# A change to a kernel

A Trainium2 kernel in Tile. Each change is traced through the code before it is run; then its result is given, and at the end why.

## The inputs

From the reference program:

~~~python
D_MODEL = 1024
BATCH = 1
SEQ = 512
DEPTH = 2
GRID_W = 64
CTX_LEN = 256
N_MIXERS = 2
N_HEADS = 16
HEAD_DIM = D_MODEL // N_HEADS
NA_KH = 8
NA_KW = 16
NA_QCB = NA_KW
NA_KCB = 2 * NA_KW
WA_KV_HEADS = 4
WA_GROUPS = N_HEADS // WA_KV_HEADS
WA_WINDOW = 128
WA_BLOCK = 128
D_FF = 2816
FFN_RES = 0.5
ROPE_BASE = 10000.0
N_MOD = 9
ALPHA = (2 * DEPTH) ** 0.25
BETA = (8 * DEPTH) ** -0.25
LN_EPS = 1e-5
NEG_INF = -1e30
N_NA_LAYERS = (DEPTH + 1) // 2
N_WA_LAYERS = DEPTH // 2
kernel_name = "hybrid_natten_swa_macaron_deepnorm"
_drawn_inputs = setup_inputs
def setup_inputs(seed: int = 0) -> dict:
    key = jax.random.key(seed)
    ks = jax.random.split(key, 16)
    f32 = jnp.float32
    dq = N_HEADS * HEAD_DIM
    dkv = WA_KV_HEADS * HEAD_DIM
    def nrm(k, shape, s):
        return jax.random.normal(k, shape, f32) * s
    return {
        "x": nrm(ks[0], (BATCH, SEQ, D_MODEL), 1.0),
        "c": nrm(ks[1], (BATCH, D_MODEL), 1.0),
        "ctx": nrm(ks[2], (BATCH, CTX_LEN, D_MODEL), 1.0),
        "c_ctx": nrm(ks[3], (D_MODEL,), 1.0),
        "w_mod": nrm(ks[4], (DEPTH, D_MODEL, N_MOD * D_MODEL), 0.5 * D_MODEL ** -0.5),
        "b_mod": nrm(ks[5], (DEPTH, N_MOD * D_MODEL), 0.02),
        "ln_g": 1.0 + nrm(ks[6], (DEPTH, 3, D_MODEL), 0.02),
        "ln_b": nrm(ks[7], (DEPTH, 3, D_MODEL), 0.02),
        "ffn_w_in": nrm(ks[8], (DEPTH, 2, D_MODEL, 2 * D_FF), D_MODEL ** -0.5),
        "ffn_w_out": nrm(ks[9], (DEPTH, 2, D_FF, D_MODEL), BETA * D_FF ** -0.5),
        "na_w_qkv": nrm(ks[10], (N_NA_LAYERS, D_MODEL, 3 * dq), D_MODEL ** -0.5),
        "na_w_o": nrm(ks[11], (N_NA_LAYERS, dq, D_MODEL), BETA * dq ** -0.5),
        "na_rpb": nrm(ks[12], (N_NA_LAYERS, N_HEADS, 2 * NA_KH - 1, 2 * NA_KW - 1), 0.1),
        "wa_w_qkv": nrm(ks[13], (N_WA_LAYERS, D_MODEL, dq + 2 * dkv), D_MODEL ** -0.5),
        "wa_w_o": nrm(ks[14], (N_WA_LAYERS, dq, D_MODEL), BETA * dq ** -0.5),
        "wa_sinks": nrm(ks[15], (N_WA_LAYERS, N_HEADS), 0.5),
    }
def setup_inputs(seed=0):
    import zlib
    import numpy as np
    out = dict(_drawn_inputs(seed))
    spreads = {}
    factors = {'ctx': 165.672, 'b_mod': 8.0, 'na_rpb': 58.878, 'wa_sinks': 178.929, 'c_ctx': 3.771}
    for name, (base, spread) in spreads.items():
        noise = np.random.default_rng([zlib.crc32(name.encode()), seed]).standard_normal(out[name].shape)
        drawn = base * np.exp(spread * noise) if base else spread * noise
        out[name] = __import__('jax').numpy.asarray(drawn.astype(out[name].dtype))
    for name, factor in factors.items():
        out[name] = (out[name] * factor).astype(out[name].dtype)
    return out
~~~

## The kernel

This version passes the check below. Parts that the changes do not touch are left out, as marked.

~~~python
import math
from contextlib import ExitStack
import concourse.bass as bass
import concourse.tile as tile
from concourse import mybir
from concourse._compat import with_exitstack
F32 = mybir.dt.float32
F32R = mybir.dt.float32r
BF16 = mybir.dt.bfloat16
I32 = mybir.dt.int32
AF = mybir.ActivationFunctionType
ALU = mybir.AluOpType
AX = mybir.AxisListType
PSUM = bass.MemoryType.PSUM
DRAM = bass.MemoryType.DRAM
P = 128
D = 1024
DT = D // P
NL = 512
NC = 256
NT = NL + NC
FF = 2816
NF = FF // P
NCH = NF // 2
EPS = 1e-5
ALPHA = 4.0 ** 0.25
BIG = 1e30
NH = 16
SLABS = 12
RING = 8
RAWS = 5
RW = 63
@with_exitstack
def hybrid_kernel(ctx: ExitStack, tc: tile.TileContext, h0, cc, crow, wmod, wmodt, bmod, lnp, wst,
                  rpbp, nmask, sinks, ropec, rmat, ident, wmask, out):
    nc = tc.nc
    cp = ctx.enter_context(tc.tile_pool(name="cp", bufs=1))
    rp = ctx.enter_context(tc.tile_pool(name="rp", bufs=1))
    wp = ctx.enter_context(tc.tile_pool(name="wp", bufs=1))
    tp = ctx.enter_context(tc.tile_pool(name="tp", bufs=1))
    pp = ctx.enter_context(tc.tile_pool(name="pp", bufs=1, space=PSUM))
    dp = ctx.enter_context(tc.tile_pool(name="dp", bufs=1, space=DRAM))
    banks = {"mm": 2, "s": 2, "c": 2, "t": 1, "o": 1}
    def bank(tag, nm):
        return pp.tile([P, 512], F32, tag=tag, name=nm, bufs=banks[tag])
    def t2(nm, tag="t2"):
        return tp.tile([P, 512], F32, tag=tag, name=nm, bufs={"t2": 6, "ln": 2, "sl": 2}[tag])
    c_sb = cp.tile([P, DT, 32], F32, name="c_sb")
    nc.sync.dma_start(c_sb[:], cc[:])
    idn = cp.tile([P, P], F32, name="idn")
    nc.scalar.dma_start(idn[:], ident[:])
    sel = cp.tile([P, 2], F32, name="sel")
    nc.vector.tensor_reduce(out=sel[:], in_=idn[:].rearrange("p (j s) -> p s j", j=4)[:, 0:2, :], axis=AX.X, op=ALU.add)
    bmod_sb = cp.tile([P, 2, 72], F32, name="bmod_sb")
    nc.scalar.dma_start(bmod_sb[:], bmod[:])
    lnp_sb = cp.tile([P, 2, 6, DT], F32, name="lnp_sb")
    nmask_sb = cp.tile([P, 3, 32], F32, name="nmask_sb")
    nsink = cp.tile([P, NH], F32, name="nsink")
    rm_sb = cp.tile([P, P], F32, name="rm_sb")
    onesd = cp.tile([P, P], F32, name="onesd")
    nc.vector.memset(onesd[:], 1.0 / D)
    zero = cp.tile([P, 4], F32, name="zero")
    nc.vector.memset(zero[:], 0.0)
    mod = [cp.tile([P, 72, 2], F32, name=f"mod{i}") for i in range(2)]
    nc.vector.memset(mod[1][:], 0.0)
    nc.scalar.activation(c_sb[:], c_sb[:], AF.Silu)
    z = [rp.tile([P, NT], F32, name=f"z{d}") for d in range(DT)]
    zl = [t[:, 0:NL] for t in z]
    zspare = rp.tile([P, NL], F32, name="zspare")
    uh = [rp.tile([P, NT], F32R, name=f"uh{d}") for d in range(DT)]
    ul = [rp.tile([P, NT], F32R, name=f"ul{d}") for d in range(DT)]
    def zt(d, c0, c1):
        return zl[d][:, c0:c1] if c1 <= NL else z[d][:, c0:c1]
    wpos, loaded = [0], [None]
    def flat_or_tiles(t, src):
        return t[:] if len(src.shape) == 2 else t[:].rearrange("p (k c) -> p k c", c=P)
    def raw_quarter(src, nm):
        raw = wp.tile([P, 512], F32, tag="wr", name=f"wr{nm}", bufs=RAWS)
        loaded[0] = nc.sync.dma_start(flat_or_tiles(raw, src), src)
        return raw
    def ring_pair(nm):
        return [wp.tile([P, 512], F32R, tag=f"w{x}", name=f"w{x}{nm}", bufs=RING) for x in "hl"]
    def split_w(hi, lo, src, mem=None, eng=nc.gpsimd, y=None):
        nc.scalar.copy(hi[:], src[:])
        if mem is None:
            x = eng.tensor_tensor(out=lo[:], in0=src[:], in1=hi[:].bitcast(F32), op=ALU.subtract)
            if eng is nc.vector:
                behind(x, y)
        else:
            nc.scalar.activation(lo[:], src[:], AF.Copy, scale=-1.0)
            nc.gpsimd.dma_start(flat_or_tiles(lo, mem), mem, accum_op=ALU.add)
    ph, phase_of = {}, [None, ExitStack()]
    def phase(x):
        if phase_of[0] != x:
            phase_of[1].close()
            ph.clear()
            phase_of[0] = x
            ph[x] = phase_of[1].enter_context(tc.tile_pool(name=f"ph{x}", bufs=1, reuse_waits="tile"))
    def wunit(slabs=False, again=None, adding=False):
        i = wpos[0] if again is None else again
        if again is None:
            wpos[0] += 1
        hs, ls = [], []
        for q in range(4):
            nm = f"{i}_{q}" + ("" if again is None else "b")
            mem = wst[i, :, q * 512:(q + 1) * 512]
            raw = raw_quarter(mem, nm)
            if slabs:
                hi, lo = [ph[slabs].tile([P, 512], F32R, tag="slab", name=f"w{x}{nm}", bufs={"S": SLABS, "L": 16}[slabs])
                          for x in "hl"]
            else:
                hi, lo = ring_pair(nm)
            split_w(hi, lo, raw, mem if adding else None)
            hs.append(hi)
            ls.append(lo)
        return hs, ls
    def kw(w, k, c0, c1):
        return [t[k // 2][:, k % 2 * 256 + c0:k % 2 * 256 + c1] for t in w]
    def rw(w, i, c0, c1):
        return [t[c0 // 256][:, i * 256 + c0 % 256:i * 256 + c0 % 256 + c1 - c0] for t in w]
    last_pe, agenda = [None], {}
    def at(point):
        for f in agenda.pop(point, ()):
            f()
    def mm3(ps, a, b, first, last):
        nc.tensor.matmul(ps, a[0], b[0], start=first, stop=False)
        nc.tensor.matmul(ps, a[0], b[1], start=False, stop=False)
        last_pe[0] = nc.tensor.matmul(ps, a[1], b[0], start=False, stop=last)
    def mmk(ps, w, m0, c0, c1, k0=0):
        for k in range(DT):
            kk = (k + k0) % DT
            mm3(ps, kw(w, kk, m0, m0 + P), [t[kk][:, c0:c1] for t in (uh, ul)], k == 0, k == DT - 1)
    def gemv(layer, ch, pieces, tag):
        nm = f"{layer}_{ch}"
        ps = bank(tag, f"gm{nm}")
        kt = 0
        for t in pieces:
            for j in range(t.shape[1]):
# ... lines 139 to 141 left out
                kt += 1
        ev = t2(f"gev{nm}")
        nc.scalar.copy(ev[:], ps[:])
        pt = bank(tag, f"gt{nm}")
        for j in range(4):
            nc.tensor.matmul(pt[:, 2 * j:2 * j + 2], ev[:, j * P:(j + 1) * P], sel[:], start=True, stop=True)
        for a in range(2):
            t = ch * 2 + 8 * a if ch < 4 else ch * 4 + 2 * a
            nc.vector.tensor_tensor(out=mod[layer][:, t:t + 2, :], in0=pt[:, 4 * a:4 * a + 4].rearrange("p (t s) -> p t s", s=2),
                                    in1=bmod_sb[:, layer, t:t + 2, None].broadcast_to([P, 2, 2]), op=ALU.add)
    bg, last, last_exp, wtq = [], [None], [None], [0]
    def gemv_dve(layer, *ranges):
        def products(t, half, cb, out, junk):
            wtq[0] += 1
            nm = f"wt{layer}_{t}_{half}"
            if phase_of[0] != "T":
                w = t2(nm)
            else:
                w = zspare if wtq[0] % 4 == 0 else t2(nm, "ln") if wtq[0] % 4 == 2 else \
                    ph["T"].tile([P, 512], F32, tag="wt", name=nm, bufs=2)
            nc.sync.dma_start(w[:], wmodt[layer, t, half])
            for st in sorted(out):
                x = nc.vector.tensor_tensor_reduce(out=junk[:], in0=w[:], in1=cb[st], scale=1.0, scalar=0.0,
                                                   op0=ALU.mult, op1=ALU.add, accum_out=out[st])
                behind(x, last[0])
                yield
        def rows_of_c(t0, half, streams):
            res = {}
            for st in streams:
                res[st] = t2(f"cr{layer}_{t0}_{half}_{st}")
                nc.sync.dma_start(res[st][:], crow[st, half:half + 1, :].broadcast_to([P, 512]))
            return res
        def steps():
            junk = t2(f"jk{layer}_{ranges[0][0]}", "ln")
            legs = [(r, half) for i, r in enumerate(ranges) for half in ((0, 1), (1, 0))[i % 2]]
            cb, now, ahead = {}, None, None
            for i, ((t0, t1, streams), half) in enumerate(legs):
                if i % 2 == 0:
                    acc = tp.tile([P, 48, 2, 2], F32, tag="gacc", name=f"ga{layer}_{t0}", bufs=1)[:, 0:t1 - t0]
                if half != now:
                    raws = ahead or rows_of_c(t0, half, streams)
                    now, cb, ahead = half, {}, None
                    for st in raws:
                        cb[st] = bank("ot"[st], f"cb{layer}_{t0}_{half}_{st}")[:]
                        behind(nc.scalar.activation(cb[st], raws[st][:], AF.Silu), last_exp[0])
                for t in range(t0, t1):
                    if t == t1 - 1 and i + 1 < len(legs) and legs[i + 1][1] != now:
                        ahead = rows_of_c(legs[i + 1][0][0], legs[i + 1][1], legs[i + 1][0][2])
                    yield from products(t, half, cb, {st: acc[:, t - t0, half, st:st + 1] for st in streams}, junk)
                if i % 2:
                    n = len(streams)
                    nc.vector.tensor_tensor(out=acc[:, :, 0, 0:n], in0=acc[:, :, 0, 0:n], in1=acc[:, :, 1, 0:n], op=ALU.add)
                    nc.vector.tensor_tensor(out=mod[layer][:, t0:t1, 0:n], in0=acc[:, :, 0, 0:n],
                                            in1=bmod_sb[:, layer, t0:t1, None].broadcast_to([P, t1 - t0, n]), op=ALU.add)
        bg.append((sum(2 * len(st) * (t1 - t0) for t0, t1, st in ranges), steps()))
    pace = [0.0, 0.0]
    def tick():
        pace[1] += pace[0]
        while bg and pace[1] >= 1:
            pace[1] -= 1
            if next(bg[0][1], "end") == "end":
                bg.pop(0)
    def mvec(layer, m):
        return mod[layer][:, m * 8:m * 8 + 8, :]
    def derive(layer, ln, mlayer, m, q=None):
        nm = f"{layer}_{ln}_{mlayer}_{m}_{q}"
        sl = slice(0, DT) if q is None else slice(q * 2, q * 2 + 2)
        n = sl.stop - sl.start
        sc = cp.tile([P, n, 2], F32, name=f"sc{nm}")
# ... lines 211 to 213 left out
        bi = cp.tile([P, n, 2], F32, name=f"bi{nm}")
# ... lines 215 to 219 left out
        ag = cp.tile([P, DT], F32, name=f"ag{nm}")
        ab = cp.tile([P, DT], F32, name=f"ab{nm}")
# ... lines 222 to 224 left out
    def gate(layer, m, w):
        gt = cp.tile([P, DT, 2], F32, name=f"gt{layer}_{m}")
        nc.vector.tensor_scalar(out=gt[:], in0=mvec(layer, m), scalar1=w, scalar2=None, op0=ALU.mult)
        return gt
    def rows(t):
        return t.rearrange("p (c r) -> p r c", r=8)
    def rowm(t):
        return t.rearrange("p (r c) -> p r c", c=64)
    def mod_out(nm, d, c0, c1, st, prm, rm=False, dd=None):
# ... lines 234 to 240 left out
        elif nm == "l0_1":
            uf = gp.tile([P, 256], F32, tag="gs", name=f"uf{nm}_{d}", bufs=6)
        elif n <= 256:
            uf = ph["S"].tile([P, 256], F32, tag="v", name=f"uf{nm}_{d}", bufs=9)
# ... lines 245 to 254 left out
        return hi, nc.vector.tensor_tensor(out=lo, in0=uv, in1=uo.bitcast(F32), op=ALU.subtract)
    def keep(d, c0, c1, prm, rm=False):
        zs = zt(d, c0, c1)
        if rm:
            room = zspare[:] if d == 0 else z[d - 1][:, 0:NL]
            nc.gpsimd.tensor_scalar(out=rowm(room), in0=rows(zs), scalar1=prm[2][:, d:d + 1], scalar2=prm[3][:, d:d + 1],
                                    op0=ALU.mult, op1=ALU.add)
            zl[d] = room
        elif prm[2] is None:
            nc.gpsimd.tensor_scalar(out=zs, in0=zs, scalar1=ALPHA, scalar2=0.0, op0=ALU.mult, op1=ALU.add)
        else:
            nc.gpsimd.tensor_scalar(out=zs, in0=zs, scalar1=prm[2][:, d:d + 1], scalar2=prm[3][:, d:d + 1],
                                    op0=ALU.mult, op1=ALU.add)
    def behind(x, y):
        if y is not None and x.ins.engine == y.ins.engine:
            tc.add_manual_dep(x.ins, y.ins.name, mybir.DependencyInfo(
                mybir.DependencyClass.NoSync, mybir.DependencyReason.DATA), reason="order")
    last_rstd, hold = [None], [None]
    def add(eng, out, a, b):
        behind(eng.tensor_tensor(out=out, in0=a, in1=b, op=ALU.add), hold[0])
    def rstd(nm, ve, n, room=None):
        y, t = [tp.tile([P, 4], F32, tag=x, name=f"{x}{nm}", bufs=2)[:, :n] for x in "yt"]
        t = t if room is None else room
        nc.vector.tensor_scalar(out=y.bitcast(I32), in0=ve.bitcast(I32), scalar1=-0.5, scalar2=float(0x5F3759DF),
                                op0=ALU.mult, op1=ALU.add)
        for _ in range(3):
            nc.vector.tensor_tensor(out=t, in0=ve, in1=y, op=ALU.mult)
            nc.vector.scalar_tensor_tensor(out=t, in0=t, scalar=-0.5, in1=y, op0=ALU.mult, op1=ALU.mult)
            last_rstd[0] = nc.vector.scalar_tensor_tensor(out=y, in0=t, scalar=1.5, in1=y, op0=ALU.add, op1=ALU.mult)
        return y
    def center(d, c0, c1, pm, made=None):
        zs = zt(d, c0, c1)
        x = nc.vector.tensor_tensor(out=zs, in0=zs, in1=pm, op=ALU.subtract)
        behind(x, hold[0])
        if made is not None:
            made.append(x)
        return zs
    def total(nm, n, src, split, part):
        accs = [t2(f"{nm}_{i}")[:, :n] for i in range(2)]
        a = src(0, accs[0])
# ... lines 295 to 304 left out
    def spread(nm, y, n, tag):
        pr = bank(tag, f"pr{nm}")
        for j in range(n // P):
            x = nc.tensor.matmul(pr[:, j * P:(j + 1) * P], y[:, j:j + 1].broadcast_to([P, P]), idn[:], start=True, stop=True)
            behind(x, last_pe[0])
        return pr[:, :n], x
    def layer_norm_pe(nm, c0, c1, tags, between):
        n = c1 - c0
        nj = n // P
        pm = bank(tags[0], f"pm{nm}")[:, :n]
        for d in range(DT):
            nc.tensor.matmul(pm, onesd[:], zt(d, c0, c1), start=d == 0, stop=d == DT - 1)
        pv, made = bank(tags[1], f"pv{nm}"), []
        nc.tensor.matmul(pv[:, :nj], idn[:], zero[:, :nj], start=True, stop=False)
        for d in range(DT):
            zs = center(d, c0, c1, pm, made)
            sq = t2(f"sq{nm}_{d}", "ln")[:, :n]
            nc.scalar.activation(sq, zs, AF.Square)
            for j in range(nj):
                nc.tensor.matmul(pv[:, j:j + 1], sq[:, j * P:(j + 1) * P], onesd[:, 0:1], start=False,
                                 stop=d == DT - 1 and j == nj - 1)
        between(made[-1])
        ve = tp.tile([P, 4], F32, tag="ve", name=f"ve{nm}", bufs=2)[:, :nj]
        nc.vector.tensor_scalar(out=ve, in0=pv[:, :nj], scalar1=EPS, scalar2=None, op0=ALU.add)
        pr, _ = spread(nm, rstd(nm, ve, nj), n, tags[2])
        def norm(d):
            return nc.vector.tensor_tensor(out=zt(d, c0, c1), in0=zt(d, c0, c1), in1=pr, op=ALU.mult)
        return norm
    prev_ln, kept = [None], []
    def layer_norm(nm, c0, c1, tag, pool=False):
        n = c1 - c0
        nj = n // P
        v = {}
        def sums():
            v["bk"] = bk = bank(tag, f"pm{nm}")
            v["part"] = bk[:, 256:256 + n] if n <= 256 else bank("t", f"pp{nm}")[:]
            v["acc"] = total(f"as{nm}", n, lambda d, acc: zt(d, c0, c1), 4, v["part"])
        def mean():
            v["pm"] = v["bk"][:, 0:n]
            behind(nc.tensor.matmul(v["pm"], onesd[:], v["acc"], start=True, stop=True), last_pe[0])
        def centers():
            zs = [center(d, c0, c1, v["pm"]) for d in range(DT)]
            def square(d, acc):
                sq = acc if acc is not None else t2(f"sq{nm}_{d}", "ln")[:, :n]
                nc.scalar.activation(sq, zs[d], AF.Square)
                return sq
            if not pool:
                v["acc"] = total(f"aq{nm}", n, square, 3, v["part"])
                return
            v["acc"] = acc = t2(f"aq{nm}")[:, :n]
            for d in range(DT):
                sq = t2(f"sq{nm}_{d}", "ln")[:, :n] if d else acc
                nc.gpsimd.tensor_tensor(out=sq, in0=zs[d], in1=zs[d], op=ALU.mult)
                if d:
                    nc.gpsimd.tensor_tensor(out=acc, in0=acc, in1=sq, op=ALU.add)
        def variance():
            pv = bank(tag, f"pv{nm}")
            for j in range(nj):
                x = nc.tensor.matmul(pv[:, j:j + 1], v["acc"][:, j * P:(j + 1) * P], onesd[:, 0:1], start=True, stop=True)
                behind(x, prev_ln[0])
                behind(x, last_pe[0])
            ve = pv[:, 8:8 + nj]
            nc.vector.tensor_scalar(out=ve, in0=pv[:, :nj], scalar1=EPS, scalar2=None, op0=ALU.add)
            v["y"] = rstd(nm, ve, nj, pv[:, 16:16 + nj])
        def spreading():
            v["pr"], prev_ln[0] = spread(nm, v["y"], n, tag)
        def norm(d):
            return nc.vector.tensor_tensor(out=zt(d, c0, c1), in0=zt(d, c0, c1), in1=v["pr"], op=ALU.mult)
        return [sums, mean, centers, variance, spreading], norm
    def mods(nm, norm, c0, c1, st, prm, rm):
        done = []
        for d in range(DT):
            x = norm(d)
            if d >= 2:
                behind(x, done[d - 2][0])
            if d >= 3:
                behind(x, done[d - 3][1])
            done.append(mod_out(nm, d, c0, c1, st, prm, rm))
    def accumulate(pd, d, c0, c1, st, gt):
        last[0] = nc.vector.scalar_tensor_tensor(out=zt(d, c0, c1), in0=pd, scalar=gt[:, d, st:st + 1], in1=zt(d, c0, c1),
                                       op0=ALU.mult, op1=ALU.add)
    def ffn(nm, groups, gt, mid, post, units=(), opened={}, head=None, apart=None):
        units = list(units)
        head = head or groups
        def unit(slabs=False):
            return units.pop(0) if units else wunit(slabs)
        def av(w, f, g, gh, gl, ps=None, k0=0):
            c0, c1, st = g
            n = c1 - c0
            if ps:
                pa, pv = ps
            else:
                pa = bank("mm", f"pa{nm}_{f}_{c0}")
                mmk(pa[:, :n], w, 0, c0, c1, k0)
                at(f"pa{nm}_{f}_{c0}")
                pv = bank("c", f"pv{nm}_{f}_{c0}")
                mmk(pv[:, :n], w, P, c0, c1, k0)
                at(f"pv{nm}_{f}_{c0}")
            sl = t2(f"sl{nm}_{f}_{c0}", "sl")
            nc.scalar.activation(sl[:, :n], pa[:, :n], AF.Silu)
            last[0] = nc.vector.tensor_tensor(out=pv[:, :n], in0=pv[:, :n], in1=sl[:, :n], op=ALU.mult)
            nc.scalar.copy(gh[:, c0:c1], pv[:, :n])
            evacuated[0] = nc.vector.tensor_tensor(out=gl[:, c0:c1], in0=pv[:, :n], in1=gh[:, c0:c1].bitcast(F32), op=ALU.subtract)
        turn = [0]
        def next_bank(nm):
            turn[0] += 1
            return bank(("mm", "s", "c")[turn[0] % 3], nm)
        def down(w, ci, gs, g, spread, tags="sst"):
            c0, c1, st = g
            for d in range(DT):
                pn = f"pd{nm}_{ci}_{c0}_{d}"
                pd = (next_bank(pn) if spread else bank(tags[d % 3], pn))[:, :c1 - c0]
                for i in range(2):
                    mm3(pd, rw(w, i, d * P, (d + 1) * P), [t[:, c0:c1] for t in gs[i]], i == 0, i == 1)
                accumulate(pd, d, c0, c1, st, gts[0])
                at(pn)
                if thin[0]:
                    tick()
        gts, thin = [], [False]
        nb = groups[-1][1] // 256
        n2 = nb * P
        def half(t, h):
            return t[:, 0:nb * 256].rearrange("p (a s b) -> p s a b", s=2, b=P)[:, h]
        def as_half(t):
            return t.rearrange("p (a b) -> p a b", b=P)
        ts = [[[None, None] for _ in range(4)] for _ in range(3)]
        paced, evacuated = nb == 3, [None]
        def op(eng, out, a, b, o):
            a, b = [half(y[0], y[1]).bitcast(F32) if isinstance(y, tuple) else as_half(y) for y in (a, b)]
            x = eng.tensor_tensor(out=as_half(out), in0=a, in1=b, op=o)
            if paced:
                behind(x, last[0])
        def save(saved):
            for j in range(4):
                for x, t in enumerate((uh, ul)):
                    nc.sync.dma_start(saved[x, j].rearrange("p (a b) -> p a b", b=P), half(t[j], 1).bitcast(F32))
        def sums(j):
            x1, x2 = [bank("s", f"x{nm}_{j}_{i}")[:, 0:n2] if paced else t2(f"x{nm}_{j}_{i}")[:, 0:n2] for i in range(2)]
            x3 = t2(f"x{nm}_{j}_2")[:, 0:n2]
            k = j + 4
            op(nc.vector, x1, (uh[j], 1), (uh[j], 0), ALU.subtract)
            op(nc.vector, x1, x1, (ul[j], 1), ALU.add)
            op(nc.vector, x1, x1, (ul[j], 0), ALU.subtract)
            op(nc.gpsimd, x3, (uh[k], 1), (uh[j], 1), ALU.subtract)
            op(nc.gpsimd, x3, x3, (ul[k], 1), ALU.add)
            op(nc.gpsimd, x3, x3, (ul[j], 1), ALU.subtract)
            op(nc.vector, x2, (uh[k], 1), x1, ALU.subtract)
            op(nc.vector, x2, x2, (ul[k], 1), ALU.add)
            for i, x in enumerate((x1, x2, x3)):
                hi, lo = [ph["T"].tile([P, 384], F32R, tag=f"T{i}{j}{y}", name=f"T{nm}_{i}_{j}{y}", bufs=1)[:, 0:n2] for y in "hl"]
                nc.scalar.copy(hi, x)
                y = nc.vector.tensor_tensor(out=lo, in0=x, in1=hi.bitcast(F32), op=ALU.subtract)
                if paced:
                    behind(y, last[0])
                ts[i][j] = [as_half(hi), as_half(lo)]
        def fourth():
            for j in range(4):
                x = t2(f"x{nm}_{j}_4")[:, 0:n2]
                k = j + 4
                for i, (a, b, o) in enumerate(((ts[1][j][0], half(uh[k], 0), ALU.subtract), (ts[1][j][1], half(ul[k], 0), ALU.subtract))):
                    y = x if i == 0 else t2(f"x{nm}_{j}_5")[:, 0:n2]
                    nc.gpsimd.tensor_tensor(out=as_half(y), in0=a.bitcast(F32), in1=b.bitcast(F32), op=o)
                behind(nc.vector.tensor_tensor(out=x, in0=x, in1=y, op=ALU.add), evacuated[0])
                nc.scalar.copy(half(uh[j], 1), as_half(x))
                nc.vector.tensor_tensor(out=half(ul[j], 1), in0=as_half(x), in1=half(uh[j], 1).bitcast(F32), op=ALU.subtract)
        def restore(saved):
            for j in range(4):
                for x, t in enumerate((uh, ul)):
                    nc.sync.dma_start(half(t[j], 1).bitcast(F32), saved[x, j].rearrange("p (a b) -> p a b", b=P))
        def quarters(u):
# ... lines 475 to 477 left out
            def tt(n, a, b, o):
                t = t2(f"S{u}_{n}")
                nc.gpsimd.tensor_tensor(out=t[:], in0=a[:], in1=b[:], op=o)
                return t
            def pair(n, src):
                hi, lo = ring_pair(f"{u}_{n}")
                split_w(hi, lo, src, eng=nc.vector if nb == 2 and n in ("a11", "a12", "a22", "s3") else nc.gpsimd,
                        y=evacuated[0])
                return hi, lo
# ... lines 487 to 493 left out
        def seven(un, u, gh, gl):
# ... lines 495 to 497 left out
            def product(n, b):
                ps = next_bank(f"p{n}{un}")
                for k in range(4):
                    mm3(as_half(ps[:, 0:n2]), [t[:, k * P:(k + 1) * P] for t in w[n]], b[k], k == 0, k == 3)
                return ps[:, 0:n2]
            def op(out, x, y, o=ALU.add):
                last[0] = nc.vector.tensor_tensor(out=out, in0=x, in1=y, op=o)
            def finish(v, x, h):
                op(v, v, x, ALU.mult)
                nc.scalar.copy(half(gh, h), as_half(v))
                op(half(gl, h), as_half(v), half(gh, h).bitcast(F32), ALU.subtract)
            sa, sb = [t2(f"y{un}_{i}", "sl")[:, 0:n2] for i in range(2)]
            va, vb = [ph["T"].tile([P, 384], F32, tag=f"y{i}", name=f"y{i}{un}", bufs=2 - i)[:, 0:n2] for i in range(2)]
# ... lines 511 to 516 left out
            tick()
            if mid is not None:
                bias_rows(1)
            op(vb, product(3, ts[0]), va)
# ... lines 521 to 529 left out
            x = product(6, x4)
            op(x, va, x, ALU.subtract)
            finish(x, sa, 0)
            tick()
        if mid is not None:
            mid()
        gts.append(gt())
        late_downs, js, saved = [], [], None
        s0 = 2
        weight = [1.2 if bg and opened else 0, 0] + [1.0] * (NCH - 1 - s0) + [1.5]
        each = sum(n + 1 for n, _ in bg) / (sum(weight) - 0.1)
        def g_tiles(ci, pool=None):
            pool, tag, n = (ph["L"], "lg", 4) if pool else (gp, "gs", 6)
            return [[pool.tile([P, NT], F32R, tag=tag, name=f"g{x}{nm}_{ci}_{i}", bufs=n) for x in "hl"] for i in range(2)]
        a, b = groups
        for ci in range(s0):
            if ci == 0 and apart:
                phase("S")
            if ci:
                phase("T")
                pace[0] = each * weight[ci] / 4
            if ci == s0 - 1:
                saved = dp.tile([2, 4, P, n2], F32, name=f"sv{nm}")
                save(saved)
                js = list(range(4))
                for _ in range(1 if paced else 4):
                    sums(js.pop(0))
            thin[0] = ci == 0 and weight[0] > 0
            if thin[0]:
                pace[0] = each * weight[0] / 20
            w = [unit("S" if i == 2 and ci == 0 and apart else False) for i in range(3)]
            gs = g_tiles(ci)
            def avs(*todo):
                for g, i in todo:
                    av(w[i], f"{ci}_{i}", g, *gs[i], opened.get((i, g)) if ci == 0 else None)
                    if thin[0] or ci:
                        tick()
                    if ci == s0 - 1 and js:
                        sums(js.pop(0))
            def dn(g):
                down(w[2], f"{ci}", gs, g, thin[0] or ci > 0, "sss" if apart else "sst")
            if ci == 0 and apart:
                for g in head:
                    avs((g, 0), (g, 1))
                    dn(g)
            else:
                avs(*([(g, i) for g in head for i in range(2)] if ci == 0 else [(a, 0), (b, 0), (a, 1), (b, 1)]))
                dn(a)
                dn(b)
            thin[0] = False
            if ci == s0 - 1:
                fourth()
            if mid is not None and ci == 1:
                bias_tables()
        for ci in range(s0, NCH - 1):
            pace[0] = each * weight[ci] / 14
            gs = g_tiles(ci)
            def lagging(ci=ci, gs=gs, u=wpos[0] + 2):
                w = wunit(again=u, adding=True)
                for g in ([(0, NL, 0)] if nb == 2 else groups):
                    down(w, f"{ci}", gs, g, True)
            for i in range(2):
                seven(f"{nm}_{ci}_{i}", wpos[0] + i, *gs[i])
                if mid is not None:
                    bias_rows(1)
                while i == 0 and late_downs:
                    late_downs.pop()()
            late_downs.append(lagging)
            wpos[0] += 3
# ... lines 599 to 601 left out
        wpos[0] += 3
        gl = g_tiles("l", True)
        thin[0] = bool(bg)
        pace[0] = each * weight[-1] / 10
        ws = [wunit(again=u)]
        av(ws[0], "l_0", a, *gl[0], None, 4)
        tick()
        wd = [wunit("L", again=u - 1)]
        down(wd[0], f"{NCH - 2}", gs, a, True)
        ws.append(wunit(again=u + 1))
        av(ws[1], "l_1", a, *gl[1], None, 4)
        tick()
        if thin[0]:
            pace[0] = 1
            while bg:
                tick()
        thin[0] = False
        wd.append(wunit("L", again=u + 2))
        down(wd[1], "l", gl, a, True)
        for i in range(2):
            av(ws[i], f"l_{i}", b, *gl[i], None, 4)
        post(0)
        down(wd[0], f"{NCH - 2}", gs, b, False, "sss")
        down(wd[1], "l", gl, b, False, "sss")
        post(1)
    def wo_pairs(nm, w, os, groups, gt, tags, base=0):
        for c0, c1, st in groups:
            for d in range(DT):
                pd = bank(tags[d % len(tags)], f"po{nm}_{c0}_{d}")[:, :c1 - c0]
                for i in range(2):
                    mm3(pd, rw(w, i, d * P, (d + 1) * P), [t[:, c0 - base:c1 - base] for t in os[i]], i == 0, i == 1)
                accumulate(pd, d, c0, c1, st, gt)
                at(f"po{nm}_{c0}_{d}")
    evq, trq = [0], [0]
    def evac(out, in_):
        evq[0] += 1
        if evq[0] % 2:
            nc.scalar.copy(out, in_)
        else:
            nc.vector.tensor_copy(out, in_)
    def slab(nm):
        return ph["S"].tile([P, NT], F32R, tag="slab", name=nm, bufs=SLABS)
    LOW, HIGH = slice(0, 64), slice(64, 128)
    def stack_q(q0, q1, c0, c1, src, scale):
        for q, hi, lo in ((q0, LOW, HIGH), (q1, HIGH, LOW)):
            nc.scalar.activation(q[hi, c0:c1], src[hi, :], AF.Copy, scale=scale)
            nc.vector.scalar_tensor_tensor(out=q[lo, c0:c1], in0=src[hi, :], scalar=scale, in1=q[hi, c0:c1].bitcast(F32),
                                           op0=ALU.mult, op1=ALU.subtract)
    def stack_k(k0, k1, kl0, kl1, c0, c1, src):
        for k, kl, own, other in ((k0, kl0, LOW, HIGH), (k1, kl1, HIGH, LOW)):
            nc.scalar.copy(k[own, c0:c1], src[own, :])
            nc.scalar.copy(k[other, c0:c1], src[own, :])
            nc.vector.tensor_tensor(out=kl[own, c0:c1], in0=src[own, :], in1=k[own, c0:c1].bitcast(F32), op=ALU.subtract)
            nc.scalar.copy(kl[other, c0:c1], kl[own, c0:c1].bitcast(F32))
    def scores(ps, q, k, kl, qc, kc):
        nc.tensor.matmul(ps, q[:, qc], k[:, kc], start=True, stop=False)
        nc.tensor.matmul(ps, q[:, qc], kl[:, kc], start=False, stop=True)
    def v_tiles(nm, w, js=range(NT // P), tags=("mm",)):
        res = []
        for j in js:
            ps = bank(tags[j % len(tags)], f"v{nm}_{j}")
            for k in range(DT):
                mm3(ps[:, :256], [t[k][:, j * P:(j + 1) * P] for t in (uh, ul)], kw(w, k, 0, 256), k == 0, k == DT - 1)
            at(f"v{nm}_{j}")
            vt = vtile(f"vt{nm}_{j}")
            evac(vt[:], ps[:, :256])
            res.append(vt)
        return res
    def vtile(nm):
        return ph["S"].tile([P, 256], F32, tag="v", name=nm, bufs=9)
    def transpose(nm, p, order, tags):
        trq[0] += 1
        pt = bank(tags[trq[0] % len(tags)], f"tp{nm}")
        for j, s in enumerate(order):
            nc.tensor.transpose(pt[:, j * P:(j + 1) * P], p[:, s * P:(s + 1) * P], idn[:])
        n = len(order) * P
        evac(p[:, :n], pt[:, :n])
        return p
    def pv_mm(po, terms):
        for i, t in enumerate(terms):
            for h in range(2):
                last_pe[0] = nc.tensor.matmul(po[64 * h:64 * h + 64, :], t[h][0], t[h][1], start=i == 0, stop=i == len(terms) - 1)
    def split_o(oh, ol, po):
        nc.scalar.copy(oh, po)
        nc.vector.tensor_tensor(out=ol, in0=po, in1=oh.bitcast(F32), op=ALU.subtract)
    def scale_p(p, r):
        nc.gpsimd.tensor_scalar(out=p, in0=p, scalar1=r, scalar2=0.0, op0=ALU.mult, op1=ALU.add)
    def small(tag, nm):
        return tp.tile([P, 2], F32, tag=tag, name=nm, bufs=4)
    xd = dp.tile([NH, 8, RW, 8], F32, name="xd")
    yd = dp.tile([NH, 8, 16, RW * 8], F32, name="yd")
    def constants():
        for t, src in ((lnp_sb, lnp), (nmask_sb, nmask), (rm_sb, rmat)):
            behind(nc.sync.dma_start(t[:], src[:]), loaded[0])
        nc.sync.dma_start(nsink[:], sinks[:].broadcast_to([P, NH]))
        nc.vector.tensor_scalar(out=nsink[:], in0=nsink[:], scalar1=-1.0, scalar2=None, op0=ALU.mult)
    def bias_tables():
        for r in range(8):
            behind(nc.sync.dma_start(xd[:, r], rpbp[:, :, 7 - r:15 - r]), loaded[0])
    heads = list(range(NH))
    def bias_rows(n):
        for _ in range(min(n, len(heads))):
            h = heads.pop(0)
            behind(nc.sync.dma_start(yd[h], xd[h].rearrange("r c e -> r (c e)")[:, None, :].broadcast_to([8, 16, RW * 8])),
                   loaded[0])
    KS = [0, 64, 192, 256]
    def na_mixer(gt):
# ... lines 709 to 713 left out
            def half(pr, c0, c1, again=None):
                if ws[pr] is None or again is not None:
                    ws[pr] = wunit(again=again)
                sl = qk[pr]
                tag = "c" if qd == 0 and pr else "mm"
                ps = bank(tag, f"pq{qd}_{pr}_{c0}")[:, :c1 - c0]
                mmk(ps, ws[pr], 0, c0, c1)
                at(f"pq{qd}_{pr}_{c0}")
                stack_q(*sl[0:2], c0, c1, ps, -0.125)
                ps = bank(tag, f"pk{qd}_{pr}_{c0}")[:, :c1 - c0]
                mmk(ps, ws[pr], P, c0, c1)
                at(f"pk{qd}_{pr}_{c0}")
                stack_k(*sl[2:6], c0, c1, ps)
# ... lines 727 to 730 left out
                vt = v_tiles(f"n{qd}", wv, range(4), ("mm", "c"))
                half(0, NL, NT, i0)
                half(1, NL, NT, i0 + 1)
                vt += v_tiles(f"n{qd}", wv, range(4, 6), ("mm", "c"))
# ... lines 735 to 746 left out
        def vcols(t, pr, h):
            return t[:, pr * 128 + h * 64:pr * 128 + h * 64 + 64]
        def lat(qd, pr, st, oh, ol, cbs=range(4)):
# ... lines 750 to 752 left out
            for h in range(2):
                hh = qd * 4 + pr * 2 + h
                nb = gp.tile([P, 3, 256], F32, tag="gs", name=f"nb{hh}_{cbs[0]}", bufs=6)
# ... lines 756 to 814 left out
        def o_tiles(qd):
            return [[gp.tile([P, NT], F32R, tag="gs", name=f"o{x}{qd}_{pr}", bufs=6) for x in "hl"] for pr in range(2)]
# ... lines 817 to 829 left out
        def wo2(i):
            wo_pairs(f"n2_{i}", w2, os, g3[i:i + 1], gt, ("c", "mm") if i == 0 else ("c",))
        def wo3(i):
            wo_pairs(f"n3_{i}", w3, room[i], g3[i:i + 1], gt, ("c", "mm") if i == 0 else ("c", "s"), g3[i][0])
        def lat3(i, pr):
            lat(3, pr, st, *room[i][pr], range(2 * i, 2 * i + 2))
        def c3(pr):
            cself(3, pr, st, *room[2][pr])
# ... lines 838 to 849 left out
    mkb = cp.tile([P, 2, P], BF16, name="mkb")
    idb = cp.tile([P, P], BF16, name="idb")
    nc.vector.tensor_copy(idb[:], idn[:])
    def wa_mixer(gt):
        phase("S")
        rc = []
        for i in range(2):
            t = gp.tile([P, NL], F32, tag="gs", name=f"rc{i}", bufs=6)
# ... lines 858 to 862 left out
        def rope(nm, ps, scale):
            qe = t2(f"qe{nm}")
            nc.scalar.activation(qe[:], ps[:], AF.Copy, scale=scale)
            pr = bank("mm", f"pr{nm}")
            nc.tensor.matmul(pr[:], rm_sb[:], qe[:], start=True, stop=True)
            sn = t2(f"sn{nm}")
            nc.vector.tensor_tensor(out=sn[:], in0=pr[:], in1=rc[1][:], op=ALU.mult)
            nc.gpsimd.tensor_tensor(out=qe[:], in0=qe[:], in1=rc[0][:], op=ALU.mult)
            nc.vector.tensor_tensor(out=sn[:], in0=qe[:], in1=sn[:], op=ALU.add)
            return sn
# ... lines 873 to 881 left out
        def proj(u):
            w = wunit()
            qs = []
            for i in range(2):
                ps = bank("mm", f"wq{u}_{i}")
                mmk(ps[:], w, i * P, 0, NL)
                at(f"wq{u}_{i}")
                sl = [slab(f"wq{u}_{i}_{x}") for x in range(2)]
                stack_q(*sl, 0, NL, rope(f"q{u}_{i}", ps, -0.125), 1.0)
                qs.append(sl)
            return qs
# ... lines 893 to 897 left out
        vt += v_tiles("w", wunit(again=iv), range(4, 6), ("mm", "c"))
        def attn(s, q, oh, ol, bs=range(4), tags=("t", "mm")):
            kp = s // 4
            k = ks[kp]
            hd = kp * 8 + s % 4
            po = bank("o", f"wo{s}_{bs[0]}")
            def sink(h):
                return nsink[:, hd + 4 * h:hd + 4 * h + 1]
# ... lines 906 to 963 left out
                def vcols(t, h):
                    return t[:, (kp * 2 + h) * 64:(kp * 2 + h + 1) * 64]
# ... lines 966 to 971 left out
        def o_tiles(u):
            return [[gp.tile([P, NT], F32R, tag="gs", name=f"wo{x}{u}_{i}", bufs=6) for x in "hl"] for i in range(2)]
# ... lines 974 to 981 left out
        for gi, g in enumerate(((0, 256, 0), (256, 512, 0))):
# ... lines 983 to 989 left out
    first, opened = [], []
    def open_av():
        for f in range(2):
            opened.append([(bank("mm", f"pa0a_{f}"), bank("c", f"pv0a_{f}"))] +
                          [(bank("s", "pa0a_b"), bank("s", "pv0a_b"))] * (f == 0))
    def step_av(q, f):
        for (c0, c1, _), ps in zip(g2, opened[f]):
            for i in range(2):
                for k in (2 * q, 2 * q + 1):
                    mm3(ps[i][:, :c1 - c0], kw(first[f], k, i * P, i * P + P), [t[k][:, c0:c1] for t in (uh, ul)],
                        k == 0, k == DT - 1)
    with tc.tile_pool(name="pre", bufs=1) as fp:
        open_av()
        for q in range(4):
            pieces = []
            for i in range(2):
                t = fp.tile([P, 4, 512], F32, tag="wm", name=f"wm0_{q}_{i}", bufs=7)
# ... lines 1007 to 1026 left out
    gp = ctx.enter_context(tc.tile_pool(name="gp", bufs=1))
    ctx.callback(lambda: phase_of[1].close())
    cur = {}
    def ln(key, gi, g, layer, l, mlayer, m, tag, rm=False, held=True, pool=False):
        c0, c1, st = g
        nm = f"{key}_{gi}"
        parts, norm = layer_norm(nm, c0, c1, tag, pool)
        rm = rm and c1 <= NL
        def part(p):
            hold[0] = last_rstd[0] if held else None
            p()
        def out():
            if key not in cur:
                cur[key] = derive(layer, l, mlayer, m)
            mods(nm, norm, c0, c1, st, cur[key], rm)
        def kept():
            for d in range(DT):
                keep(d, c0, c1, cur[key], rm)
        return [lambda p=p: part(p) for p in parts] + [out, kept]
    def plan(**points):
        for p, fs in points.items():
            agenda.setdefault(p, []).extend(fs)
    fin = []
    def final(gi):
        c0, c1, st = g1[gi]
        def write(gi, norm, x=None):
            c0, c1, st = g1[gi]
            for d in range(DT):
                behind(norm(d), x)
                ot = t2(f"ot{gi}_{d}", "ln" if d < 3 else "t2")[:, :c1 - c0]
                s1, s2 = lnp_sb[:, 0, 5, d:d + 1], lnp_sb[:, 1, 5, d:d + 1]
                if gi and d % 2:
                    nc.gpsimd.tensor_scalar(out=ot, in0=zt(d, c0, c1), scalar1=s1, scalar2=s2, op0=ALU.mult, op1=ALU.add)
                else:
                    nc.scalar.activation(ot, zt(d, c0, c1), AF.Identity, scale=s1, bias=s2)
                nc.sync.dma_start(out[:, d, c0:c1], ot)
        if gi:
            write(1, layer_norm_pe("fin_1", c0, c1, ("mm", "s", "mm"), lambda x: write(0, fin[0], x)))
        else:
            parts, norm = layer_norm("fin_0", c0, c1, "o")
            for p in parts:
                hold[0] = last_rstd[0]
                p()
            fin.append(norm)
    def late_gate():
        gemv_dve(0, (16, 24, (0, 1)), (40, 72, (0, 1)), (24, 40, (0, 1)))
        for _ in range(33):
            next(bg[0][1])
        bg[0] = (bg[0][0] - 33, bg[0][1])
        constants()
    def whole(x, head):
        return lambda gi: [f() for f in (x[:6] if gi == 0 else head)]
    l0 = [ln("l0", i, g, 0, 0, 0, 3, "o") for i, g in enumerate(g2)]
    l1 = [ln("l1", i, g, 0, 1, 0, 6, ("mm", "t", "o")[i], held=False, pool=i == 0) for i, g in enumerate(g3)]
    l2 = [ln("l2", i, g, 0, 2, 1, 0, "o") for i, g in enumerate(g2)]
    l3 = [ln("l3", i, g, 1, 0, 1, 3, "o", True) for i, g in enumerate(g2)]
    l4 = [ln("l4", i, g, 1, 1, 1, 6, ("mm", "o")[i], pool=i == 0) for i, g in enumerate(g1)]
    ffn("0a", g2, lambda: gate(0, 2, 0.5), late_gate, whole(l0[0], l0[1][:1]), first,
        {(f, g): ps for f in range(2) for g, ps in zip(g2, opened[f])})
    plan(pq0_0_0=l0[1][1:3], pk0_1_0=l0[1][3:4], vn0_1=l0[1][4:6] + l0[0][6:] + l0[1][6:])
    plan(pon3_0_0_7=l1[0][:1], o3_0_2=l1[0][1:2], o3_0_3=l1[0][2:3], pon2_1_256_7=l1[0][3:4], pon2_2_512_7=l1[0][4:5],
         o3_1_3=l1[0][5:], pon3_2_512_7=l1[2][:1], pon3_1_256_5=l1[2][1:3], pon3_1_256_7=l1[1][:1])
    na_mixer(gate(0, 5, 1.0))
    gemv_dve(1, (0, 24, (0, 1)))
    plan(pv0b_0_0_0=l1[1][1:2], pa0b_0_1_0=l1[1][2:3], pv0b_0_1_0=l1[2][3:4], pd0b_0_0_4=l1[2][4:], pd0b_0_0_7=l1[1][3:4],
         pa0b_0_0_512=l1[1][4:])
    ffn("0b", g2, lambda: gate(0, 8, 0.5), None, whole(l2[0], l2[1][:1]), head=[g3[0], g3[2], g3[1]], apart=True)
    gemv_dve(1, (24, 40, (0, 1)), (40, 72, (0,)))
    plan(pa1a_0_0_0=l2[0][6:], pa1a_0_1_0=l2[1][1:3], pd1a_0_0_1=l2[1][3:4], pd1a_0_0_4=l2[1][4:])
    ffn("1a", g2, lambda: gate(1, 2, 0.5), None, whole(l3[0], l3[1][:1]), apart=True)
    plan(vw_3=l3[1][1:3], wk1=l3[1][3:4], wq0_0=l3[1][4:6] + l3[0][6:] + l3[1][6:])
    plan(wo6_2=l4[0][:1], wo6_3=l4[0][1:2], wo7_2=l4[0][2:3], pow3_1_256_2=l4[0][3:4], pow3_1_256_6=l4[0][4:6],
         pow3_1_256_7=l4[1][:1])
    wa_mixer(gate(1, 5, 1.0))
    plan(pa1b_0_0_0=l4[0][6:], pv1b_0_0_0=l4[1][1:3], pd1b_0_0_3=l4[1][3:4], pd1b_0_0_7=l4[1][4:])
    ffn("1b", g1, lambda: gate(1, 8, 0.5), None, final, apart=True)
    assert not agenda, list(agenda)
def _tokens(a):
    return a.T.reshape(DT, P, -1).transpose(1, 0, 2)
def _k_unit(w):
    return w.reshape(DT, P, 256).transpose(1, 0, 2).reshape(P, 2048)
def _r_unit(w):
    return w.reshape(2, P, 4, 256).transpose(1, 2, 0, 3).reshape(P, 2048)
# ... lines 1110 to 1127 left out
    def ffn_units(i, j):
        for ci in range(NCH):
            for q in (2 * ci, 2 * ci + 1):
                units.append(_k_unit(np.concatenate([ffn_w_in[i, j][:, q * P:(q + 1) * P],
                                                     ffn_w_in[i, j][:, FF + q * P:FF + (q + 1) * P]], 1)))
            units.append(_r_unit(ffn_w_out[i, j][2 * ci * P:2 * (ci + 1) * P]))
# ... lines 1134 to 1190 left out
_NAMES = ["h0", "cc", "crow", "wmod", "wmodt", "bmod", "lnp", "wst", "rpbp", "nmask", "sinks", "ropec", "rmat", "ident", "wmask"]
def kernel(**inputs):
# ... lines 1193 to 1200 left out
    for name in _NAMES:
        a = _np.ascontiguousarray(lay[name])
        arrays[f"in_{name}_dram"] = a
        args.append(nc.dram_tensor(f"in_{name}_dram", a.shape, _mybir.dt.from_np(a.dtype), kind="ExternalInput").ap())
    args.append(nc.dram_tensor("out_0_dram", (P, DT, NL), F32, kind="ExternalOutput").ap())
# ... lines 1206 to 1210 left out
~~~

## The check

Each version is built for the chip and then run in the instruction-level simulator with its race detector on. The run must end, and the outputs must be finite and agree with the reference within bounds. A version can fail by a data race, a semaphore race, a deadlock, NaN or inf, wrong values, a read of memory that it has not written, or a refusal by the build. The simulator fills memory that was never written with NaN and refuses most reads of bytes that still belong to an earlier tile. Tile gives a tile its slot at its first write; tiles of one tag take their slots in the order in which the code first writes them, while other ready work may be reordered; a deadlock over slots is found when the kernel is built. The race detector takes semaphore waits and drains, with what follows from them, as order. Queue order serves between TensorE's matmuls and transposes, except in the row-tile case below; on another engine it does not order a compute instruction's write after an earlier compute instruction's read, whatever the distance. It also counts as data races, when nothing orders them, two engines on one PSUM bank and 32-partition quadrant, reads included; two matmuls from different row tiles of one tiling mode into one bank and quadrant; and two Pool instructions in which different Q7 cores both read or both write the same 16 partitions, the cores being counted from each operand's start partition. A wait on an engine's compute instruction covers its earlier compute instructions. Most reads of SBUF or PSUM bytes last written under another tensor's name are refused, padding included.

## Change 1, to the kernel above

~~~diff
--- before.py
+++ after.py
@@ -119,6 +119,9 @@
     def rw(w, i, c0, c1):
         return [t[c0 // 256][:, i * 256 + c0 % 256:i * 256 + c0 % 256 + c1 - c0] for t in w]
     last_pe, agenda = [None], {}
+    def plan(more=(), **points):
+        for p, fs in list(points.items()) + list(dict(more).items()):
+            agenda.setdefault(p, []).extend(fs)
     def at(point):
         for f in agenda.pop(point, ()):
             f()
@@ -438,18 +441,20 @@
             for j in range(4):
                 for x, t in enumerate((uh, ul)):
                     nc.sync.dma_start(saved[x, j].rearrange("p (a b) -> p a b", b=P), half(t[j], 1).bitcast(F32))
-        def sums(j):
-            x1, x2 = [bank("s", f"x{nm}_{j}_{i}")[:, 0:n2] if paced else t2(f"x{nm}_{j}_{i}")[:, 0:n2] for i in range(2)]
+        def sums(j, pool=False):
+            x1, x2 = [bank("s", f"x{nm}_{j}_{i}")[:, 0:n2] if paced and not pool else t2(f"x{nm}_{j}_{i}")[:, 0:n2]
+                      for i in range(2)]
+            eng = nc.gpsimd if pool else nc.vector
             x3 = t2(f"x{nm}_{j}_2")[:, 0:n2]
             k = j + 4
-            op(nc.vector, x1, (uh[j], 1), (uh[j], 0), ALU.subtract)
-            op(nc.vector, x1, x1, (ul[j], 1), ALU.add)
-            op(nc.vector, x1, x1, (ul[j], 0), ALU.subtract)
+            op(eng, x1, (uh[j], 1), (uh[j], 0), ALU.subtract)
+            op(eng, x1, x1, (ul[j], 1), ALU.add)
+            op(eng, x1, x1, (ul[j], 0), ALU.subtract)
             op(nc.gpsimd, x3, (uh[k], 1), (uh[j], 1), ALU.subtract)
             op(nc.gpsimd, x3, x3, (ul[k], 1), ALU.add)
             op(nc.gpsimd, x3, x3, (ul[j], 1), ALU.subtract)
-            op(nc.vector, x2, (uh[k], 1), x1, ALU.subtract)
-            op(nc.vector, x2, x2, (ul[k], 1), ALU.add)
+            op(eng, x2, (uh[k], 1), x1, ALU.subtract)
+            op(eng, x2, x2, (ul[k], 1), ALU.add)
             for i, x in enumerate((x1, x2, x3)):
                 hi, lo = [ph["T"].tile([P, 384], F32R, tag=f"T{i}{j}{y}", name=f"T{nm}_{i}_{j}{y}", bufs=1)[:, 0:n2] for y in "hl"]
                 nc.scalar.copy(hi, x)
@@ -536,12 +541,13 @@
         gts.append(gt())
         late_downs, js, saved = [], [], None
         s0 = 2
-        weight = [1.2 if bg and opened else 0, 0] + [1.0] * (NCH - 1 - s0) + [1.5]
+        weight = [0, 0] + [1.0] * (NCH - 1 - s0) + [1.5]
         each = sum(n + 1 for n, _ in bg) / (sum(weight) - 0.1)
-        def g_tiles(ci, pool=None):
+        def g_tiles(ci, pool=None, which=(0, 1)):
             pool, tag, n = (ph["L"], "lg", 4) if pool else (gp, "gs", 6)
-            return [[pool.tile([P, NT], F32R, tag=tag, name=f"g{x}{nm}_{ci}_{i}", bufs=n) for x in "hl"] for i in range(2)]
+            return [[pool.tile([P, NT], F32R, tag=tag, name=f"g{x}{nm}_{ci}_{i}", bufs=n) for x in "hl"] for i in which]
         a, b = groups
+        first_downs = []
         for ci in range(s0):
             if ci == 0 and apart:
                 phase("S")
@@ -552,31 +558,36 @@
                 saved = dp.tile([2, 4, P, n2], F32, name=f"sv{nm}")
                 save(saved)
                 js = list(range(4))
-                for _ in range(1 if paced else 4):
-                    sums(js.pop(0))
-            thin[0] = ci == 0 and weight[0] > 0
-            if thin[0]:
-                pace[0] = each * weight[0] / 20
-            w = [unit("S" if i == 2 and ci == 0 and apart else False) for i in range(3)]
-            gs = g_tiles(ci)
+                for _ in range(2 if opened else 1 if paced else 4):
+                    sums(js.pop(0), bool(opened))
+            w = [unit("S" if i == 2 and ci == 0 and apart else False) for i in range(1 if first_downs else 3)]
+            gs = g_tiles(ci, which=(0,) if first_downs else (0, 1))
             def avs(*todo):
                 for g, i in todo:
                     av(w[i], f"{ci}_{i}", g, *gs[i], opened.get((i, g)) if ci == 0 else None)
-                    if thin[0] or ci:
+                    if ci:
                         tick()
                     if ci == s0 - 1 and js:
                         sums(js.pop(0))
-            def dn(g):
-                down(w[2], f"{ci}", gs, g, thin[0] or ci > 0, "sss" if apart else "sst")
+            def dn(g, ci=ci, w=w, gs=gs):
+                down(w[2], f"{ci}", gs, g, ci > 0, "sss" if apart else "sst")
             if ci == 0 and apart:
                 for g in head:
                     avs((g, 0), (g, 1))
                     dn(g)
+            elif ci == 0:
+                avs(*[(g, i) for g in head for i in range(2)])
+                first_downs.append(dn)
             else:
-                avs(*([(g, i) for g in head for i in range(2)] if ci == 0 else [(a, 0), (b, 0), (a, 1), (b, 1)]))
+                avs((a, 0), (b, 0))
+                for f in first_downs:
+                    f(a)
+                    f(b)
+                    w += [unit(), unit()]
+                    gs += g_tiles(ci, which=(1,))
+                avs((a, 1), (b, 1))
                 dn(a)
                 dn(b)
-            thin[0] = False
             if ci == s0 - 1:
                 fourth()
             if mid is not None and ci == 1:
@@ -618,12 +629,16 @@
         thin[0] = False
         wd.append(wunit("L", again=u + 2))
         down(wd[1], "l", gl, a, True)
-        for i in range(2):
-            av(ws[i], f"l_{i}", b, *gl[i], None, 4)
-        post(0)
-        down(wd[0], f"{NCH - 2}", gs, b, False, "sss")
-        down(wd[1], "l", gl, b, False, "sss")
-        post(1)
+        parts = post(0)
+        av(ws[0], "l_0", b, *gl[0], None, 4)
+        for f in parts[:3]:
+            f()
+        av(ws[1], "l_1", b, *gl[1], None, 4)
+        plan({f"pd{nm}_{NCH - 2}_{b[0]}_7": parts[3:4], f"pd{nm}_l_{b[0]}_4": parts[4:]})
+        down(wd[0], f"{NCH - 2}", gs, b, True)
+        down(wd[1], "l", gl, b, True)
+        for f in post(1):
+            f()
     def wo_pairs(nm, w, os, groups, gt, tags, base=0):
         for c0, c1, st in groups:
             for d in range(DT):
@@ -1043,9 +1058,6 @@
             for d in range(DT):
                 keep(d, c0, c1, cur[key], rm)
         return [lambda p=p: part(p) for p in parts] + [out, kept]
-    def plan(**points):
-        for p, fs in points.items():
-            agenda.setdefault(p, []).extend(fs)
     fin = []
     def final(gi):
         c0, c1, st = g1[gi]
@@ -1061,13 +1073,13 @@
                     nc.scalar.activation(ot, zt(d, c0, c1), AF.Identity, scale=s1, bias=s2)
                 nc.sync.dma_start(out[:, d, c0:c1], ot)
         if gi:
-            write(1, layer_norm_pe("fin_1", c0, c1, ("mm", "s", "mm"), lambda x: write(0, fin[0], x)))
-        else:
-            parts, norm = layer_norm("fin_0", c0, c1, "o")
-            for p in parts:
-                hold[0] = last_rstd[0]
-                p()
-            fin.append(norm)
+            return [lambda: write(1, layer_norm_pe("fin_1", c0, c1, ("mm", "s", "mm"), lambda x: write(0, fin[0], x)))]
+        parts, norm = layer_norm("fin_0", c0, c1, "o")
+        fin.append(norm)
+        def part(p):
+            hold[0] = last_rstd[0]
+            p()
+        return [lambda p=p: part(p) for p in parts]
     def late_gate():
         gemv_dve(0, (16, 24, (0, 1)), (40, 72, (0, 1)), (24, 40, (0, 1)))
         for _ in range(33):
@@ -1075,7 +1087,7 @@
         bg[0] = (bg[0][0] - 33, bg[0][1])
         constants()
     def whole(x, head):
-        return lambda gi: [f() for f in (x[:6] if gi == 0 else head)]
+        return lambda gi: x[:6] if gi == 0 else head
     l0 = [ln("l0", i, g, 0, 0, 0, 3, "o") for i, g in enumerate(g2)]
     l1 = [ln("l1", i, g, 0, 1, 0, 6, ("mm", "t", "o")[i], held=False, pool=i == 0) for i, g in enumerate(g3)]
     l2 = [ln("l2", i, g, 0, 2, 1, 0, "o") for i, g in enumerate(g2)]
~~~

### Trace

1. The hunks in order.
 - `plan` moves up beside `agenda` and takes an extra dict.
 - `sums(j, pool)` can compute x1 and x2 on GpSimd in `t2` slots instead of two "s" banks.
 - `weight[0]` becomes 0, and `thin[0]` in the opening loop goes. This affects `pace` and the bank choice in `down`.
 - `g_tiles` gains `which`, for the tag "gs" with 6 slots.
 - In the opening loop, for the ffn without `apart` (only "0a"), the downs of chunk 0 move into chunk 1 through `first_downs`. Two units of chunk 1 are requested later, from rings "wh" and "wl" with 8 slots each.
 - `dn` passes `ci > 0` as `spread` where it passed `thin[0] or ci > 0`.
 - At the ffn tail, `post` returns a list of closures run at chosen points, and the last downs use `spread=True`.
 - `final` and `whole` return lists.

2. `plan`: are names and keys still sound? `list(points.items()) + list(dict(more).items())` accepts the empty tuple, and the tail passes a dict. The key `pd0a_8..._7` form comes from `f"pd{nm}_{NCH - 2}_{b[0]}_7"`, with NCH = 11 and so 9. `down` calls `at(pn)` with `pd{nm}_9_{c0}_7`, which is the same string. The second key is `pd{nm}_l_{b[0]}_4`, and `down(wd[1], "l", gl, b, ...)` visits d = 4. Both are popped. The "pd…_8" written above should read "pd0a_9_512_7".

3. `sums` with `pool=True`: do GpSimd operands touch PSUM? x1 and x2 come from `t2` when `pool` is set, and uh, ul are SBUF. `op` adds `behind(x, last[0])`, which only acts when the engines match. Legal. For "0a", two calls run with `pool`. The other two go through `avs` after (a,0) and (b,0), emptying `js`. `ts` is filled for j = 0 to 3 before `fourth()`.

4. Rings in "0a". `opened[0]` covers both groups, so the matmuls of first[0] are already in the code. `opened[1]` covers group a, and (b,1) runs `mmk` with w[1]. How many units `first` holds is in left-out lines; `step_av` indexes f = 0 and 1. With two, the third unit of chunk 0 takes the four slots of first[0]. In chunk 1 the one early unit takes those of first[1], whose last reader (b,1) is already written. After `f(a)` and `f(b)`, `w += [unit(), unit()]` takes the slots of w2 and of the early unit. The order is consistent, provided the downs of chunk 0 can run. The order of `wpos` is unchanged.

5. "gs": chunk 0 holds 4, the first pair of chunk 1 makes 6, and the second pair reuses chunk 0's first two after `f(a)` and `f(b)`. `w +=` and `gs +=` extend in place, so the defaults of `dn` see the longer lists. Chunk 0's `dn` keeps `ci=0`, its own w and gs. No wrong index.

6. Which banks do the moved downs use? `dn(g, ci=0)` calls `down(w[2], "0", gs, g, False, "sst")`, since `apart` is None. So d = 0, 1 take "s", and d = 2 takes "t", which has `banks["t"]` = 1. Before the change `thin[0]` was true here (`weight[0]` was 1.2 because bg and opened were both set), so `spread` was true and `next_bank` cycled "mm", "s", "c". Bank "t" was thereby avoided. Question: is "t" free now?

7. Who holds "t"? `mid()` is `late_gate`, called before the opening loop. It queues `gemv_dve(0, (16, 24, (0, 1)), (40, 72, (0, 1)), (24, 40, (0, 1)))` and advances it 33 times. The legs are (r0,0), (r0,1), (r1,1), (r1,0), (r2,0), (r2,1). Legs 0 and 1 give 8 tiles x 2 streams = 16 yields each, 32 in all. At leg 1, `cb[st] = bank("ot"[st], ...)` puts stream 0 in "o" and stream 1 in "t", written by the Silu activation. At leg 2 the half is still 1, so `if half != now` is false and cb stays. The 33rd step is the first product of r1. Of r1's 64 products in half 1, 63 remain, 32 of them reading the "t" tile (`in1=cb[st]`, st = 1).

8. When are those 63 written? Only `tick()` or the tail loop advances them. In chunk 0 `avs` no longer ticks. In chunk 1 `pace[0] = each * weight[1] / 4` is 0, and `pace[1]` started at 0 with `pace` never raised before, so no step runs. In `down`, `thin[0]` is False. The first advance is in chunk 2, inside `seven`.

9. Does that make a cycle? The first matmul of the d = 2 pd in chunk 0 needs the single "t" slot, which is let go only after the last reader of the cb tile. Those readers carry `behind(x, last[0])`, and in chunk 2, after its first tick, `last[0]` is a Vector op of `seven` on a `product`. Those products need ring pairs from `quarters`, requested after chunk 1's second and third units. The second of those needs the slots of chunk 0's w2, still read by the blocked d = 2 matmuls. Hence: pd on "t" waits for cb's release, cb's products wait for chunk 2's `last[0]`, that waits for ring slots, the ring waits for w2, and w2 waits for pd on "t". Reordering does not break it, since tiles of one tag are first written in code order: the cb tile comes first and pd second in "t".

10. Could the edge through `last[0]` be missing? `behind` adds it when both instructions are on the same engine. `tensor_tensor_reduce` and the ops of `seven` are both Vector. A second route exists: the accumulate of d = 2 must precede chunk 1's accumulates on the same zt, whose banks later products reuse. The cycle stands.

11. The tail, briefly. `parts[:3]` are sums, mean and centers of group a on bank "o" and, for 512 columns, "t". By then `while bg` has drained the generator, so both banks are free. Then variance runs at the d = 7 point and the rest at `l`, d = 4. For "1b", `final(1)` returns one closure run after `fin` is set. With `spread` the last downs avoid "o" and "t". Nothing earlier than step 9 fails here.

12. Weighing: the wait cycle over the one slot of "t" in ffn "0a" is certain on every schedule and met while slots are assigned at build. The remaining places closed. The forecast is a deadlock found when the kernel is built.

Verdict before the run: it deadlocks (chance of passing: 4 in 100).

### Result

The version deadlocked.

~~~text
DeadlockException: Deadlock detected!
Tile wt0_46_1_1656 (needed by I-1657, InstDMACopy from kernel.py::165) is waiting for a slot of tag 'wt' of pool 'phT' (bufs=2); all of that tag's slots are held by wt0_42_1_1498, wt0_44_1_1553.
Tile wt0_45_1_1574 (needed by I-1575, InstDMACopy from kernel.py::165) is waiting for a slot of tag 'ln' of pool 'tp' (bufs=2); all of that tag's slots are held by jk0_16_513, wt0_41_1_1480.
Tile pd0a_0_0_2_962 (needed by I-963, InstMatmult from kernel.py::129) is waiting for a slot of tag 't' of pool 'pp' (bufs=1); all of that tag's slots are held by cb0_16_1_1_561.
Tile gh0a_1_1_1122 (needed by I-1177, InstTensorCopy from kernel.py::409) is waiting for a slot of tag 'gs' of pool 'gp' (bufs=6); all of that tag's slots are held by gh0a_0_0_632, gh0a_0_1_634, gh0a_1_0_788, gl0a_0_0_633, gl0a_0_1_635, gl0a_1_0_789.
Tile pd0a_1_0_1_1242 (needed by I-1243, InstMatmult from kernel.py::129) is waiting for a slot of tag 'c' of pool 'pp' (bufs=2); all of that tag's slots are held by pv0a_1_1_0_1149, pv0a_1_1_512_1204.
Tile pd0a_1_0_6_1282 (needed by I-1283, InstMatmult from kernel.py::129) is waiting for a slot of tag 's' of pool 'pp' (bufs=2); all of that tag's slots are held by pd0a_1_0_0_1234, pd0a_1_0_3_1258.
Tile pd0a_1_512_0_1298 (needed by I-1299, InstMatmult from kernel.py::129) is waiting for a slot of tag 'mm' of pool 'pp' (bufs=2); all of that tag's slots are held by pd0a_1_0_2_1250, pd0a_1_0_5_1274.
Tile wr7_01_1580 (needed by I-1581, InstDMACopy from kernel.py::79) is waiting for a slot of tag 'wr' of pool 'wp' (bufs=5); all of that tag's slots are held by wr6_00_1402, wr6_01_1404, wr6_10_1406, wr6_11_1408, wr7_00_1578.
Tile x0a_2_5_1378 (needed by I-1379, InstTensorTensor from kernel.py::471) is waiting for a slot of tag 't2' of pool 'tp' (bufs=6); all of that tag's slots are held by wt0_40_1_598, x0a_0_4_1362, x0a_0_5_1364, x0a_1_4_1369, x0a_1_5_1371, x0a_2_4_1376.
[cut]
~~~

## Trying a fix

Steps 6 to 9 found it: pd0a_0_0_2 waits for tag 't', whose one slot cb0_16_1_1 holds. The printed message is cut, without this fault. A repair must keep chunk 0's moved downs off "t"; restoring `spread` for them alone leaves the moves intact.

~~~diff
--- before.py
+++ after.py
@@ -571,5 +571,5 @@
                         sums(js.pop(0))
             def dn(g, ci=ci, w=w, gs=gs):
-                down(w[2], f"{ci}", gs, g, ci > 0, "sss" if apart else "sst")
+                down(w[2], f"{ci}", gs, g, ci > 0 or not apart, "sss")
             if ci == 0 and apart:
                 for g in head:
~~~

Chunk 0's 16 downs in "0a" again rotate over "mm", "s" and "c", whose earlier users finish without a pending product, so w2 and the "gs" slots come free. The risk is wt0_40_1: it keeps one of six "t2" slots until the first tick of chunk 2, while `sums`, `fourth` and `quarters` share five. Printed uses seem to fit, but lines left out of `quarters` and `seven` could need more, and the new tail has never run. Chance of passing: 80 in 100.

The patched version passed the check.

The run confirms that keeping chunk 0's downs off "t" ends the deadlock; the patched version was not run on a chip. The patch cures the fault and gives up only the fixed bank choice there. "The printed message is cut, without this fault" is false: it prints the line of `pd0a_0_0_2_962`. "Must" is too strong: writing the "t" row's products before these downs should also serve. The endorsed step 9 has a false ring leg.

## Why change 1 failed

A single-slot tag gives its slot to one live tile at a time, in code order; the check's rules and the message give that. The old code was protected because `thin[0]` was true, so `down` used `next_bank`, which never gives "t", and its ticks advanced the products.

The circle does not close through the weight ring, as step 9 has it. The moved downs still hold chunk 0's "gs" tiles, so `gh0a_1_1_1122` waits, and with it the end of the `av` calls for (a, 1) and (b, 1) of chunk 1. `fourth` puts its Vector add behind `evacuated[0]`, set by the call for (b, 1), and its `x` tiles hold the five "t2" slots that `wt0_40_1_598` leaves. Chunk 2's `S` tiles, the Vector op in `last[0]` and the pending products behind it likely wait there. The precise closing edge stays likely, since the message lists waits without edges.

On a chip. The build stops while the instructions are being ordered, so no program exists and nothing reaches a chip.

The trace in hindsight. Steps 6 to 8 decided it, and the rule of step 9 about code order in "t" holds. Step 2's false key, "The key `pd0a_8..._7` form", was corrected there to `pd0a_9_512_7`. Step 9's ring leg is false, and with it step 4's placing of chunk 1's later units in w2's slots. All five `wr` slots are held by chunk 2's `wr6` and `wr7` tiles, and `pd0a_1_0_0_1234` and `pd0a_1_0_5_1274`, whose first matmuls read chunk 1's third unit, already hold banks. So chunk 1's second and third units had their ring slots while the blocked d = 2 matmuls still had to read w2. Step 5 took "gs" to be free after `f(a)` and `f(b)`, which is where the wait passed. Step 4 rested on left-out lines for the number of units in `first`. The patched version settles the doubts of steps 3, 5 and 11 for the simulator: Pool sums, the split `gs` tiles and the tail closures stand there unchanged.

To carry over. When a change moves a user of a tag or gives it another tag, list which tiles of that tag are still live there. If they can hold all of its slots, check that for at least one of them the last use does not wait, directly or through other slots and ordering edges, for work that needs the blocked user. A single-slot tag is the tightest case.
